# A hybrid recurrent and forget-gated paged-attention layer step with feed-forward layers

A Trainium2 kernel in raw Bass, and a series of changes to it. Each change is traced through the code, then its result is given.

The kernel keeps the activations `X` in SBUF for 1024 prompt columns and 32 sample columns and runs a recurrent block, a feed-forward layer, an attention block over eight pairs of heads, and a second feed-forward layer. Each projection other than the recurrent gates is a job on TensorE: the sync engine loads raw weights into one of two halves of `WR`, ScalarE and VectorE split them into `WH` and `WL`, and VectorE reads the result out of PSUM. In attention, each pair runs 17 units, one for the paged samples and 16 for blocks of the prompt, through logits in `S_ps`, a softmax in two halves of `SB`, transposes in `T_ps` and products in `O_ps`. Many SBUF buffers share bytes at hand-chosen offsets in different phases. Every order between engines comes from counting semaphores, whose expected values are computed from the job, chunk, pair and unit numbers.

## The inputs

The reference program's inputs, by name, type and shape:

~~~text
x_prompt: float32 [1, 1024, 1024]
x_sample: float32 [8, 4, 1024]
cache_k: float32 [20, 128, 16, 64]
cache_v: float32 [20, 128, 16, 64]
cache_logf: float32 [20, 128, 16]
state_lru_h: float32 [1, 8, 1024]
state_lru_conv: float32 [1, 8, 3, 1024]
state_ffn_conv: float32 [2, 8, 2, 3072]
page_table: int32 [8, 2]
norm_a_g: float32 [1, 1024]
w_a_in: float32 [1, 1024, 2048]
conv_a_w: float32 [1, 4, 1024]
conv_a_b: float32 [1, 1024]
w_a_gate: float32 [1, 8, 128, 256]
b_a_gate: float32 [1, 8, 256]
lru_lambda: float32 [1, 1024]
w_a_out: float32 [1, 1024, 1024]
norm_f_g: float32 [2, 1024]
w_f_in: float32 [2, 1024, 6144]
conv_f_w: float32 [2, 3, 3072]
conv_f_b: float32 [2, 3072]
w_f_out: float32 [2, 3072, 1024]
norm_kv_g: float32 [1024]
w_kv: float32 [1024, 2064]
b_forget: float32 [16]
norm_b_g: float32 [1, 1024]
w_q: float32 [1, 1024, 1024]
w_o: float32 [1, 1024, 1024]
norm_out_g: float32 [1024]
~~~

## The kernel

This version passes the check below. Parts that the changes do not touch are left out, as marked.

~~~python
from contextlib import ExitStack
import numpy as np
import concourse.bass as bass
from concourse import mybir
F32 = mybir.dt.float32
F32R = mybir.dt.float32r
BF16 = mybir.dt.bfloat16
I32 = mybir.dt.int32
ALU = mybir.AluOpType
ACT = mybir.ActivationFunctionType
P = 128
D = 1024
KT = D // P
SEQ = 1024
DB, DS = 8, 4
NS = DB * DS
T = SEQ + NS
CH = T // 3
TAIL = SEQ - 2 * CH
NH, HD = 16, 64
NHP = NH // 2
PAST, PAGE = 256, 128
NPG = PAST // PAGE
DF = 3 * D
FT = 6
FSTEPS = DF // P // FT
FJ = 2 * FT + KT
NQB = SEQ // P
WA, WF = 4, 3
EPS = 1e-6
NEG = -3.0e38
SCALE = HD ** -0.5
DK = PAST + NS
UNITS = 1 + 2 * NQB
J_REC, J_BR, J_AOUT, J_F0 = 0, KT, 2 * KT, 3 * KT
J_FG = J_F0 + FSTEPS * FJ
J_QKV = J_FG + 1
J_O = J_QKV + 3 * NHP
J_F1 = J_O + KT
J_END = J_F1 + FSTEPS * FJ
BLOCKS = [7, 0, 6, 1, 5, 2, 4, 3]
UNIT_OF = [None] + [(h, i) for h in range(2) for i in BLOCKS]
KSTEPS = [3] + [1] * 16 + [3, 2]
SLOT_OF_JOB_END = {5: 0, 13: 1, 18: 2}
def hybrid_step_kernel(nc, ins, outs):
    ctx = ExitStack()
    with ctx:
        base = (nc.sbuf_base + 31) // 32 * 32
        end = [base]
        def at(name, shape, dt, offset):
            return nc.alloc_sbuf_tensor_at(name, shape, dt, offset=offset)
# ... lines 52 to 56 left out
        def sem(name):
            return ctx.enter_context(nc.semaphore(name))
        X = at("X", [P, KT, T], F32, region(KT * T))
        XH = at("XH", [P, KT, T], F32R, region(KT * T))
        XL = at("XL", [P, KT, T], F32R, region(KT * T))
        o_y = region(2 * KT * T)
        end_y = o_y + 8 * KT * T
        YH = at("YH", [P, KT, T], F32R, o_y)
        YL = at("YL", [P, KT, T], F32R, o_y + 4 * KT * T)
        WR = at("WR", [P, 2, KT * P], F32, region(2 * KT * P))
        WH = at("WH", [P, 2, KT * P], F32R, region(2 * KT * P))
        WL = at("WL", [P, 2, KT * P], F32R, region(2 * KT * P))
        RS = at("RS", [P, T], F32, region(T))
        o_u = region(2 * T)
        U = at("U", [P, 2, T], F32, o_u)
# ... lines 72 to 78 left out
        def lay(o, name, shape, dt):
            words = int(np.prod(shape[1:]))
            return at(name, shape, dt, o), o + (4 * words + 31) // 32 * 32
        RW = SEQ + WA - 1 + DB * (DS + WA - 1)
        CW = RW - (WA - 1)
# ... lines 84 to 86 left out
        GR = at("GR", [P, 2, T], F32, o); o += 8 * T
        GI = at("GI", [P, 2, T], F32, o); o += 8 * T
        TM = at("TM", [P, 2, T], F32, o); o += 8 * T
        XCH = at("XCH", [P, T], F32R, o); o += 4 * T
        XCL = at("XCL", [P, T], F32R, o); o += 4 * T
        GWH = at("GWH", [P, KT, 2 * P], F32R, o); o += 8 * KT * P
        GWL = at("GWL", [P, KT, 2 * P], F32R, o); o += 8 * KT * P
        assert o <= end_y
        GWR = at("GWR", [P, KT, 2 * P], F32, o_u)
# ... lines 96 to 104 left out
        FYH = at("FYH", [P, FT, T], F32R, o_y)
        FYL = at("FYL", [P, FT, T], F32R, o_y + 4 * FT * T)
        GW = SEQ + WF - 1 + DB * (DS + WF - 1)
        FW = GW - (WF - 1)
# ... lines 109 to 117 left out
        QS = at("QS", [P, T], F32, o); o += 4 * T
        KS = at("KS", [P, T], F32, o); o += 4 * T
        VS = at("VS", [P, T], F32, o); o += 4 * T
        QH = at("QH", [P, SEQ], F32R, o); o += 4 * SEQ
        QL = at("QL", [P, SEQ], F32R, o); o += 4 * SEQ
        KH = at("KH", [P, SEQ], F32R, o); o += 4 * SEQ
        KL = at("KL", [P, SEQ], F32R, o); o += 4 * SEQ
        VH = at("VH", [P, NQB, P], F32R, o); o += 4 * SEQ
        VL = at("VL", [P, NQB, P], F32R, o); o += 4 * SEQ
        SB = at("SB", [P, 2, SEQ], F32, o); o += 8 * SEQ
        o_p = o
        PTH = at("PTH", [P, 2, SEQ], F32R, o); o += 8 * SEQ
        PTL = at("PTL", [P, 2, SEQ], F32R, o); o += 8 * SEQ
        NF = at("NF", [P, SEQ], F32, o); o += 4 * SEQ
        DFc = at("DFc", [P, DK], F32, o); o += 4 * DK
        SEL = at("SEL", [P, 2 * NS], F32, o); o += 8 * NS
        QD = at("QD", [P, DB, 2, DS], F32, o); o += 8 * NS
        assert o <= end_y
        CC = at("CC", [P, DB, PAST], F32, o_u)
        QXd = at("QXd", [P, DB, DB * 2 * DS + 2 * DS], F32, o_c)
        QX = QXd[:, :, :].rearrange("p a b -> p (a b)")[:, 0:2 * NS * DB].rearrange("p (b c) -> p b c", b=DB)
        DM = at("DM", [2 * NS, DK], F32, o_c + 4 * 576)
        VN = at("VN", [NS, P], F32, o_p + 12 * SEQ)
        PTD = at("PTD", [P, 3 * 2 * NS], F32, o_p + 12 * SEQ + 4 * 256)
        C0 = at("C0", [P, DK], F32, o_p)
        C1 = at("C1", [P, DK], F32, o_p + 4 * DK)
        CN = at("CN", [NS, DK], F32, o_p + 8 * DK)
        LP = at("LP", [P, NPG, DB, NH], F32, o_p + 12 * DK)
        LNX = at("LNX", [NS, DB, NH], F32, o_p + 12 * DK + 4 * 256)
        ON16 = at("ON16", [NH, SEQ], F32, o_p + 12 * DK + 4 * 384)
        o_t = o_c + 4 * 864
        nmax = at("nmax", [P, UNITS], F32, o_t)
        lsum = at("lsum", [P, UNITS], F32, o_t + 4 * 32)
        linv = at("linv", [P, UNITS], F32, o_t + 4 * 64)
        bfg = at("bfg", [NH, 1], F32, o_t + 4 * 96)
        identB = at("identB", [P, P], BF16, o_t + 4 * 128)
        maskB = at("maskB", [P, P], BF16, o_t + 4 * 192)
        psum = ctx.enter_context(nc.psum_tensor("psum", [P, 8, 512], F32))
        def acc(slot):
            return psum[:, 3 * slot:3 * slot + 3, 0:CH]
        S_ps = psum[:, 3:5, :].rearrange("p a b -> p (a b)")
        T_ps = psum[:, 5:7, :].rearrange("p a b -> p (a b)")
        O_ps = psum[:, 7, :]
        gain_ld, ones_ld, const_ld, gw_ld = sem("gain_ld"), sem("ones_ld"), sem("const_ld"), sem("gw_ld")
        x_ld = [sem(f"x_ld{n}") for n in range(KT)]
        raw_ld = [sem("raw_ld0"), sem("raw_ld1")]
        w_gained, w_hi, w_ready = sem("w_gained"), sem("w_hi"), sem("w_ready")
        job_done, acc_read = sem("job_done"), sem("acc_read")
        x_hi, x_lo, sq_done, sq_sum = sem("x_hi"), sem("x_lo"), sem("sq_done"), sem("sq_sum")
        ms_done, sqrt_done, rstd_ready = sem("ms_done"), sem("sqrt_done"), sem("rstd_ready")
# ... lines 168 to 176 left out
        f_pad, f_par, f_win, f_rows = sem("f_pad"), sem("f_par"), sem("f_win"), sem("f_rows")
        f_c1, f_c2, f_c3, f_gelu = sem("f_c1"), sem("f_c2"), sem("f_c3"), sem("f_gelu")
        h_done, h_hi, h_lo, f_out = sem("h_done"), sem("h_hi"), sem("h_lo"), sem("f_out")
        b_const, fg_one, fg_step, fg_act = sem("b_const"), sem("fg_one"), sem("fg_step"), sem("fg_act")
        lf_ready, lf_out, nf_out = sem("lf_ready"), sem("lf_out"), sem("nf_out")
        lnt, lnx, df_mm, df_rd, qx_zero = sem("lnt"), sem("lnx"), sem("df_mm"), sem("df_rd"), sem("qx_zero")
        nf_ld, sel_ld = sem("nf_ld"), sem("sel_ld")
        cc_ld = [sem(f"cc_ld{b}") for b in range(DB)]
        q_hi, q_lo, k_hi, k_lo, qd_done = sem("q_hi"), sem("q_lo"), sem("k_hi"), sem("k_lo"), sem("qd_done")
        v_t, v_hi, v_lo, vn_rd = sem("v_t"), sem("v_hi"), sem("v_lo"), sem("vn_rd")
        qk_done, s_read, e_done, rl_done = sem("qk_done"), sem("s_read"), sem("e_done"), sem("rl_done")
        p_norm, t_done, pt_hi, pt_lo = sem("p_norm"), sem("t_done"), sem("pt_hi"), sem("pt_lo")
        pv_done, o_read, k_out, v_out = sem("pv_done"), sem("o_read"), sem("k_out"), sem("v_out")
        o_hi, o_lo, res_mid, res_done = sem("o_hi"), sem("o_lo"), sem("res_mid"), sem("res_done")
        yo_done, y_out = sem("yo_done"), sem("y_out")
        def wait(eng, s, v):
            if not isinstance(v, int) or v > 0:
                eng.wait_ge(s, v)
        def fixed(first, per, step):
            return (first + per * step, 0, 0) if isinstance(step, int) else (first, per, step)
        def shape_of(J):
            for f in (J_F0, J_F1):
                if f <= J < f + FSTEPS * FJ:
                    return (KT * P if (J - f) % FJ < 2 * FT else FT * P), False
            if J == J_FG:
                return KT * NH, True
            return KT * P, J_QKV <= J < J_O
        def load_weights(sp, src, first, per=0, step=0):
            first, per, step = fixed(first, per, step)
            J, par, (n, _) = first + per * step, first % 2, shape_of(first)
            wait(sp, w_ready, J - 1)
            sp.dma_start(WR[:, par, 0:n], src).then_inc(raw_ld[par], 16)
        def hi_weights(act, first, per=0, step=0):
# ... lines 210 to 215 left out
            else:
                act.wait_ge(raw_ld[par], 16 * (first // 2 + 1 + per // 2 * step))
            wait(act, job_done, J - 1)
            nc.scalar.activation(WH[:, par, 0:n], WR[:, par, 0:n], ACT.Copy).then_inc(w_hi, 1)
        def lo_weights(dve, first, per=0, step=0):
            first, per, step = fixed(first, per, step)
            if first >= J_END:
                return
            J, par, (n, _) = first + per * step, first % 2, shape_of(first)
            dve.wait_ge(w_hi, J + 1)
            nc.vector.tensor_tensor(WL[:, par, 0:n], WR[:, par, 0:n], WH[:, par, 0:n].bitcast(F32),
                                    ALU.subtract).then_inc(w_ready, 1)
# ... lines 228 to 236 left out
        def job(pe, first, per, step, xh, xl, nk=KT, before_k=None, after_k=None, m=P):
            J, par = first + per * step, first % 2
            pe.wait_ge(w_ready, J + 1)
            wait(pe, acc_read, J - 1)
            for k in range(nk):
                if before_k:
                    before_k(k)
                mm = k_step(k, par, par, xh, xl, nk, m)
                if k == nk - 1:
                    mm.then_inc(job_done, 1)
                if after_k:
                    after_k(k)
        def square_to(d):
            return RS[:, :] if d == 0 else U[:, d % 2, :]
# ... lines 251 to 268 left out
        def add_square(pool, p, d):
            pool.wait_ge(sq_done, KT * p + d + 1)
            if d >= 2:
                pool.wait_ge(sq_sum, 7 * p + d - 1)
            nc.gpsimd.tensor_tensor(RS[:, :], RS[:, :], square_to(d), ALU.add).then_inc(sq_sum, 1)
        def sum_squares(pool, p):
            for d in range(1, KT):
                add_square(pool, p, d)
        PIECES = [(6, 0, 512), (7, 512, SEQ), (6, SEQ, T)]
# ... lines 278 to 294 left out
        def thirds(x):
            return x.rearrange("p (a b) -> p a b", a=3)
        def windows(x, start, rows):
            return x[:, start:start + DB * rows].rearrange("p (b r) -> p b r", r=rows)
# ... lines 299 to 308 left out
        def scaled(dve, slot, out):
            return nc.vector.tensor_tensor(thirds(out), acc(slot), thirds(RS[:, :]), ALU.mult)
        def i_times_xc(pool, n):
            pool.wait_ge(gate_rd, 6 * (n + 1))
            nc.gpsimd.tensor_tensor(GI[:, n % 2, :], GI[:, n % 2, :], XC[:, n % 2, 0:T],
                                    ALU.mult).then_inc(ix_done, 1)
        block = ctx.enter_context(nc.Block())
        @block.sync
        def _(sp):
# ... lines 318 to 328 left out
            sp.dma_start(ident[:, :], ins["ident"]).then_inc(const_ld, 16)
            sp.dma_start(ptab[:, :], ins["pages"]).then_inc(const_ld, 16)
            sp.wait_ge(sq_sum, 7)
            sp.dma_start(GWR[:, :, :], ins["wg"]).then_inc(gw_ld, 16)
# ... lines 333 to 344 left out
            def ffn(L, step):
                first, fs = (J_F0, J_F1)[L], L * FSTEPS + step
                wait(sp, f_c3, 2 * FT * fs)
                sp.dma_start(fpar[:, :, :], ins["fpar"][L, step]).then_inc(f_par, 16)
                sp.dma_start(fst[:, :, :, :], ins["fst"][L, step]).then_inc(f_par, 16)
# ... lines 350 to 360 left out
            ffn(0, FSTEPS - 1)
            load_weights(sp, ins["wfg"], J_FG)
            load_weights(sp, ins["wqkv"][0, 0], J_QKV)
            sp.wait_ge(job_done, J_FG)
            sp.wait_ge(f_out, 32 * FSTEPS)
            for dst, name in ((C0, "c0"), (C1, "c1"), (CN, "cn"), (DM, "dm"), (bfg, "bfg"),
                              (identB, "ident16"), (maskB, "mask16")):
                sp.dma_start(dst[:, :], ins[name]).then_inc(b_const, 16)
            sp.wait_ge(const_ld, 80)
            page = [sp.value_load(ptab[0:1, j:j + 1], min_val=0, max_val=ins["clf"].shape[0] - 1)
                    for j in range(DB * NPG)]
            for b in range(DB):
                for g in range(NPG):
                    sp.dma_start(LP[:, g, b, :], ins["clf"][page[NPG * b + g]]).then_inc(b_const, 16)
            sp.wait_ge(sq_sum, 7 * 3)
            def load_cache(name, hp):
                for b in range(DB):
                    for g in range(NPG):
                        sp.dma_start(CC[:, b, g * PAGE:(g + 1) * PAGE],
                                     ins[name][page[NPG * b + g], hp]).then_inc(cc_ld[b], 16)
            load_cache("ck", 0)
            sp.dma_start(SEL[:, :], ins["sel"][0]).then_inc(sel_ld, 16)
            load_weights(sp, ins["wqkv"][0, 1], J_QKV + 1)
            load_weights(sp, ins["wqkv"][0, 2], J_QKV + 2)
            sp.wait_ge(lf_ready, 1)
            sp.dma_start(outs["logf"], VS[0:NH, :]).then_inc(lf_out, 16)
            sp.wait_ge(fg_step, 4)
            sp.dma_start(ins["nf"], KS[0:NH, 0:SEQ]).then_inc(nf_out, 16)
            sp.wait_ge(nf_out, 16)
            load_weights(sp, ins["wqkv"][1, 0], J_QKV + 3)
            sp.wait_ge(acc_read, J_QKV + 2)
            sp.dma_start(outs["k"][0], KS[:, :]).then_inc(k_out, 16)
            def pair(c, t):
                hp, u0, last = c + 2 * t, UNITS * c + 2 * UNITS * t, c == NHP - 1
                sp.wait_ge(acc_read, J_QKV + 3 * c + 3 + 6 * t)
                sp.dma_start(outs["v"][hp], VS[:, :]).then_inc(v_out, 16)
                wait(sp, s_read, u0)
                sp.dma_start(NF[:, :], ins["nf"][2 * hp, :].partition_broadcast(P)).then_inc(nf_ld, 16)
                if not last:
                    load_weights(sp, ins["wqkv"][hp + 1, 1], J_QKV + 3 * c + 4, 6, t)
                sp.wait_ge(qk_done, u0 + 1)
                load_cache("cv", hp)
                if not last:
                    sp.dma_start(SEL[:, :], ins["sel"][hp + 1]).then_inc(sel_ld, 16)
                    load_weights(sp, ins["wqkv"][hp + 1, 2], J_QKV + 3 * c + 5, 6, t)
                    sp.wait_ge(pv_done, u0 + 1)
                    load_cache("ck", hp + 1)
                sp.wait_ge(s_read, u0 + 1 + NQB)
                sp.dma_start(NF[:, :], ins["nf"][2 * hp + 1, :].partition_broadcast(P)).then_inc(nf_ld, 16)
                if c == NHP - 2:
                    load_weights(sp, ins["wo"][0], J_O)
                elif not last:
                    load_weights(sp, ins["wqkv"][hp + 2, 0], J_QKV + 3 * c + 6, 6, t)
                if not last:
                    sp.wait_ge(acc_read, J_QKV + 3 * c + 5 + 6 * t)
                    sp.dma_start(outs["k"][hp + 1], KS[:, :]).then_inc(k_out, 16)
# ... lines 417 to 433 left out
        def _(pool):
            nc.gpsimd.memset(RB[:, :, 0:WA - 1], 0.0).then_inc(a_pad, 1)
            nc.gpsimd.memset(aS[:, :, :, 0:1], 0.0).then_inc(a_pad, 1)
            sum_squares(pool, 0)
            pool.wait_ge(const_ld, 80)
            def conv_rows(n):
                wait(pool, xc_done, 2 * (n - 1))
                nc.gpsimd.tensor_copy(windows(RB[:, n % 2, :], WA - 1 + SEQ, DS + WA - 1)[:, :, 0:WA - 1],
                                      cst[:, n, :, :]).then_inc(a_win, 1)
            conv_rows(0)
            conv_rows(1)
            for n in range(KT):
                pool.wait_ge(acc_read, J_REC + n + 1)
                nc.gpsimd.tensor_copy(cop[:, n, :], RB[:, n % 2, SEQ:SEQ + WA - 1]).then_inc(a_rows, 1)
                nc.gpsimd.tensor_copy(cos[:, n, :, :],
                                      windows(RB[:, n % 2, :], WA - 1 + SEQ, DS + WA - 1)[:, :, DS:]
# ... lines 450 to 456 left out
            sum_squares(pool, 1)
            pool.wait_ge(job_done, J_F0)
            nc.gpsimd.memset(GB[:, 0:WF - 1], 0.0).then_inc(f_pad, 1)
            def gain(first, per=0, t=0):
                par, (n, _) = first % 2, shape_of(first)
                w = WR[:, par, 0:n].rearrange("p (k m) -> p k m", k=KT)
                g = gains[:, 3 if first >= J_QKV and (first - J_QKV) % 3 == 0 else 2, :]
                pool.wait_ge(raw_ld[par], 16 * (first // 2 + 1 + per // 2 * t))
                nc.gpsimd.tensor_tensor(w, w, g.unsqueeze(2).to_broadcast([P, KT, n // KT]),
                                        ALU.mult).then_inc(w_gained, 1)
            for d in range(1, KT):
                if d >= KT - 2:
                    gain(J_FG + d - (KT - 2))
                add_square(pool, 2, d)
            nc.gpsimd.memset(ON16[:, :], 1.0).then_inc(fg_one, 1)
            gain(J_QKV + 1)
            gain(J_QKV + 2)
            gain(J_QKV + 3)
            def pair(c, t):
                for r in (4, 5, 6):
                    if J_QKV + 3 * c + r < J_O:
                        gain(J_QKV + 3 * c + r, 6, t)
            over_pairs(pool, pair)
            sum_squares(pool, 3)
            pool.wait_ge(job_done, J_F1)
            nc.gpsimd.memset(GB[:, 0:WF - 1], 0.0).then_inc(f_pad, 1)
            sum_squares(pool, 4)
        @block.scalar
        def _(act):
# ... lines 486 to 492 left out
            for func, n in ((ACT.Exp, 1), (ACT.Ln, 2)):
                act.wait_ge(lam_step, n)
                nc.scalar.activation(clam[:, :, 0], clam[:, :, 0], func,
                                     bias=(0.0 if func == ACT.Exp else cvec[:, 1:2])).then_inc(lam_step, 1)
            act.wait_ge(gw_ld, 16)
            nc.scalar.activation(GWH[:, :, :], GWR[:, :, :], ACT.Copy).then_inc(gw_hi, 1)
# ... lines 499 to 522 left out
            def y_split_hi(n):
                act.wait_ge(y_done, n + 1)
                nc.scalar.activation(YH[:, n, :], U[:, n % 2, :], ACT.Copy).then_inc(y_hi, 1)
# ... lines 526 to 550 left out
            def conv_rows(f):
                nc.scalar.activation(windows(GB[:, :], WF - 1 + SEQ, DS + WF - 1)[:, :, 0:WF - 1],
                                     fst[:, f, :, :], ACT.Copy).then_inc(f_win, 1)
            def ffn(L, step, last):
# ... lines 555 to 557 left out
                for j in range(FJ):
                    f = j // 2
                    F = L * FSTEPS * FT + f + FT * step
# ... lines 561 to 594 left out
            def pair(c, t):
                hp, u0 = c + 2 * t, UNITS * c + 2 * UNITS * t
                def jq(r):
                    return J_QKV + 3 * c + r, 6, t
                wait(act, qk_done, u0)
                act.wait_ge(acc_read, J_QKV + 3 * c + 2 + 6 * t)
                nc.scalar.activation(QH[:, :], QS[:, 0:SEQ], ACT.Copy).then_inc(q_hi, 1)
                nc.scalar.activation(KH[:, :], KS[:, 0:SEQ], ACT.Copy).then_inc(k_hi, 1)
                wait(act, pv_done, u0)
                act.wait_ge(v_t, 1 + 2 * c + 4 * t)
                nc.scalar.activation(VH[:, :, :].rearrange("p a b -> p (a b)"), T_ps[:, 0:SEQ],
                                     ACT.Copy).then_inc(v_hi, 1)
                act.wait_ge(v_t, 2 + 2 * c + 4 * t)
                nc.scalar.activation(VN[:, :], O_ps[0:NS, 0:P], ACT.Copy).then_inc(vn_rd, 1)
                if c < NHP - 1:
                    hi_weights(act, *jq(4))
                for v in range(UNITS + 2):
                    if v < UNITS:
                        rows, n = (2 * NS, DK) if v == 0 else (P, P * (UNIT_OF[v][1] + 1))
                        act.wait_ge(s_read, u0 + v + 1)
                        nc.scalar.activation(SB[0:rows, v % 2, 0:n], SB[0:rows, v % 2, 0:n], ACT.Exp,
                                             bias=nmax[0:rows, v:v + 1], scale=-1.0,
                                             accum_out=lsum[0:rows, v:v + 1]).then_inc(e_done, 1)
                    if v == 1:
                        act.wait_ge(t_done, u0 + v)
                        nc.scalar.activation(PTD[:, 0:4 * NS], T_ps[:, 0:4 * NS], ACT.Copy)
                        nc.scalar.activation(PTD[0:NS, 4 * NS:6 * NS], T_ps[0:NS, 4 * NS:6 * NS],
                                             ACT.Copy).then_inc(pt_hi, 1)
                    elif 2 <= v <= UNITS:
                        n = P * (UNIT_OF[v - 1][1] + 1)
                        act.wait_ge(t_done, u0 + v)
                        act.wait_ge(pv_done, u0 + max(v - 2, 1))
                        nc.scalar.activation(PTH[:, (v - 1) % 2, 0:n], T_ps[:, 0:n],
                                             ACT.Copy).then_inc(pt_hi, 1)
                    if v >= 2:
                        act.wait_ge(pv_done, u0 + v - 1)
                        if v == 2:
                            for h in range(2):
                                rows = slice(HD * h, HD * (h + 1))
                                o_d = O_ps[rows, 0:2 * NS].rearrange("p (b h j) -> p b h j", h=2, j=DS)
                                last_ = nc.scalar.activation(
                                    X[rows, hp, SEQ:T].rearrange("p (b j) -> p b j", j=DS),
                                    o_d[:, :, h, :], ACT.Copy)
                            last_.then_inc(o_read, 1)
                        else:
                            h, i = UNIT_OF[v - 2]
                            nc.scalar.activation(X[HD * h:HD * (h + 1), hp, P * i:P * (i + 1)],
                                                 O_ps[0:HD, 0:P], ACT.Copy).then_inc(o_read, 1)
                    if v == 6 and c < NHP - 1:
                        hi_weights(act, *jq(5))
                    if v == 14 and c < NHP - 1:
                        hi_weights(act, *jq(6))
# ... lines 647 to 660 left out
        def _(pe):
            def stream_ready(p):
                return lambda k: pe.wait_ge(x_lo, KT * p + k + 1)
# ... lines 664 to 677 left out
            for J in range(J_F0):
# ... lines 679 to 685 left out
                else:
                    job(pe, J, 0, 0, YH, YL,
                        before_k=(lambda k: pe.wait_ge(y_lo, k + 1)) if J == J_AOUT else None)
            def ffn(L, step, head=False):
                first = (J_F0, J_F1)[L]
# ... lines 691 to 695 left out
                for d in range(KT):
                    hidden = (lambda k: pe.wait_ge(h_lo, L * FSTEPS * FT + k + 1 + FT * step)) if d == 0 else None
                    job(pe, first + 2 * FT + d, FJ, step, FYH, FYL, nk=FT, before_k=hidden)
            def ffn_layer(L):
# ... lines 700 to 707 left out
            job(pe, J_QKV + 1, 0, 0, XH, XL)
            pe.wait_ge(lf_ready, 1)
            pe.wait_ge(sqrt_done, 9)
            nc.tensor.transpose(O_ps[0:NS, 0:NH], VS[0:NH, SEQ:T], ident[0:NH, 0:NH]).then_inc(lnt, 1)
            job(pe, J_QKV + 2, 0, 0, XH, XL)
            pe.wait_ge(acc_read, J_QKV + 3)
            pe.wait_ge(b_const, 16 * (7 + DB * NPG))
            pe.wait_ge(lnx, 1)
            nc.tensor.matmul(S_ps[:, 0:DK], LP[:, 0, :, :].rearrange("p b h -> p (b h)"), C0[:, :],
                             start=True, stop=False)
            nc.tensor.matmul(S_ps[:, 0:DK], LP[:, 1, :, :].rearrange("p b h -> p (b h)"), C1[:, :],
                             start=False, stop=False)
            nc.tensor.matmul(S_ps[:, 0:DK], LNX[:, :, :].rearrange("p b h -> p (b h)"), CN[:, :],
                             start=False, stop=True).then_inc(df_mm, 1)
            def pair(c, t):
# ... lines 723 to 735 left out
                def values():
                    pe.wait_ge(acc_read, J_QKV + 3 * c + 3 + 6 * t)
                    wait(pe, pt_lo, (UNITS - 1) * (c + 2 * t))
                    wait(pe, o_read, u0)
                    for kb in range(NQB):
                        mm = nc.tensor.transpose(T_ps[:, P * kb:P * (kb + 1)], VS[:, P * kb:P * (kb + 1)],
                                                 ident[:, :])
                    mm.then_inc(v_t, 1)
                    nc.tensor.transpose(O_ps[0:NS, 0:P], VS[:, SEQ:T], ident[:, :]).then_inc(v_t, 1)
                def logits(v):
                    if v > 0 or c > 0:
                        pe.wait_ge(s_read, u0 + v)
                    if v == 0:
                        pe.wait_ge(df_rd, 1)
                        pe.wait_ge(sel_ld, 16 * (c + 1) + 32 * t)
                        pe.wait_ge(qd_done, 4 * (c + 1) + 8 * t)
                        nc.tensor.matmul(S_ps[0:2 * NS, 0:DK], SEL[:, :], DFc[:, :], start=True, stop=False,
# ... lines 753 to 756 left out
                                             start=False, stop=False, skip_group_check=True)
                        nc.tensor.matmul(S_ps[0:2 * NS, PAST:DK], QD[:, :, :, :].rearrange("p b h j -> p (b h j)"),
                                         KS[:, SEQ:T], start=False, stop=True,
                                         skip_group_check=True).then_inc(qk_done, 1)
                        return
                    if v == 1:
                        pe.wait_ge(q_lo, c + 1 + 2 * t)
                        pe.wait_ge(k_lo, c + 1 + 2 * t)
                    h, i = UNIT_OF[v]
                    rows, q, n = slice(HD * h, HD * (h + 1)), slice(P * i, P * (i + 1)), P * (i + 1)
                    for a in range(0, n, 512):
                        b = min(a + 512, n)
                        for x, y, part in ((QH, KH, 0), (QH, KL, 1), (QL, KH, 2)):
                            nc.tensor.matmul(S_ps[:, a:b], x[rows, q], y[rows, a:b], start=(part == 0),
                                             stop=False, skip_group_check=True)
                    nc.tensor.matmul(S_ps[:, n - P:n], identB[:, :], maskB[:, :], start=False, stop=True,
                                     skip_group_check=True).then_inc(qk_done, 1)
                def turn(v):
                    pe.wait_ge(p_norm, u0 + v + 1)
                    if v == 0:
                        pe.wait_ge(v_lo, c + 1 + 2 * t)
                        for g in range(2):
                            nc.tensor.transpose(T_ps[:, 2 * NS * g:2 * NS * (g + 1)],
                                                SB[0:2 * NS, 0, PAGE * g:PAGE * (g + 1)],
                                                ident[0:2 * NS, 0:2 * NS])
                        nc.tensor.transpose(T_ps[0:NS, 4 * NS:6 * NS], SB[0:2 * NS, 0, PAST:DK],
                                            ident[0:2 * NS, 0:2 * NS]).then_inc(t_done, 1)
                        return
                    if v == 1:
                        pe.wait_ge(pt_hi, u0 + 1)
                    else:
                        pe.wait_ge(pt_lo, (UNITS - 1) * c + v - 1 + 2 * (UNITS - 1) * t)
                    for kb in range(UNIT_OF[v][1] + 1):
                        mm = nc.tensor.transpose(T_ps[:, P * kb:P * (kb + 1)],
                                                 SB[:, v % 2, P * kb:P * (kb + 1)], ident[:, :])
                    mm.then_inc(t_done, 1)
                def product(v):
                    if v == 0:
                        pe.wait_ge(pt_hi, u0 + 1)
                        pe.wait_ge(vn_rd, c + 1 + 2 * t)
                        nc.tensor.matmul(O_ps[:, 0:2 * NS], VN[:, :], PTD[0:NS, 4 * NS:6 * NS],
# ... lines 798 to 808 left out
                    h, i = UNIT_OF[v]
                    pe.wait_ge(pt_lo, (UNITS - 1) * c + v + 2 * (UNITS - 1) * t)
                    pe.wait_ge(o_read, u0 + v)
                    cols = slice(HD * h, HD * (h + 1))
                    for kb in range(i + 1):
# ... lines 814 to 838 left out
        def _(dve):
# ... lines 840 to 868 left out
            def branch_y(n):
                dve.wait_ge(br_gelu, n + 1)
                nc.vector.tensor_tensor(U[:, n % 2, :], U[:, n % 2, :], X[:, n, :], ALU.mult).then_inc(y_done, 1)
            def branch_lo(n):
                dve.wait_ge(y_hi, n + 1)
                nc.vector.tensor_tensor(YL[:, n, :], U[:, n % 2, :], YH[:, n, :].bitcast(F32),
                                        ALU.subtract).then_inc(y_lo, 1)
# ... lines 876 to 953 left out
            def ffn(L, step, last):
                first = (J_F0, J_F1)[L]
                def hidden_lo(f):
                    dve.wait_ge(h_hi, L * FSTEPS * FT + f + 1 + FT * step)
                    nc.vector.tensor_tensor(FYL[:, f, :], U[:, f % 2, :], FYH[:, f, :].bitcast(F32),
                                            ALU.subtract).then_inc(h_lo, 1)
                for j in range(FJ):
                    J, slot, f = first + j + FJ * step, (first + j) % 2, j // 2
                    F = L * FSTEPS * FT + f + FT * step
                    dve.wait_ge(job_done, J + 1)
                    if j < 2 * FT and j % 2 == 0:
                        wait(dve, f_rows, 2 * F)
                        scaled_in(dve, slot, GB, WF - 1, DS + WF - 1).then_inc(acc_read, 1)
                        if f > 0:
# ... lines 968 to 981 left out
                        nc.vector.scalar_tensor_tensor(
                            CB[:, c, SEQ:T].rearrange("p (b r) -> p b r", r=DS),
                            windows(GB[:, :], SEQ + 2, DS + 2)[:, :, 0:DS], fpar[:, f, 0:1],
                            windows(CB[:, c, :], SEQ + 2, DS + 2)[:, :, 0:DS],
                            ALU.mult, ALU.add).then_inc(f_c3, 1)
                    elif j < 2 * FT:
                        wait(dve, h_lo, F - 1)
                        scaled(dve, slot, U[:, f % 2, :]).then_inc(acc_read, 1)
                        lo_weights(dve, first + j + 2, FJ, step)
                        dve.wait_ge(f_gelu, F + 1)
                        dve.wait_ge(acc_read, J + 1)
                        nc.vector.tensor_tensor(U[:, f % 2, :], U[:, f % 2, :], CB[:, f % 2, 0:T],
                                                ALU.mult).then_inc(h_done, 1)
# ... lines 995 to 1009 left out
            inverse(dve, 2)
            dve.wait_ge(job_done, J_FG + 1)
            zf, lf = KS[0:NH, :], VS[0:NH, :]
            nc.vector.tensor_tensor(thirds(zf), psum[0:NH, 0:3, 0:CH], thirds(RS[0:NH, :]),
                                    ALU.mult).then_inc(acc_read, 1)
            dve.wait_ge(acc_read, J_FG + 1)
            dve.wait_ge(b_const, 16 * (7 + DB * NPG))
            nc.vector.tensor_scalar(zf, zf, bfg[:, 0:1], None, ALU.add).then_inc(fg_step, 1)
            dve.wait_ge(fg_step, 1)
            nc.vector.scalar_tensor_tensor(lf, zf, -1.0, zf, ALU.mult, ALU.min).then_inc(fg_step, 1)
            dve.wait_ge(fg_act, 2)
            nc.vector.scalar_tensor_tensor(lf, zf, 0.0, lf, ALU.min, ALU.subtract).then_inc(lf_ready, 1)
            dve.wait_ge(lf_ready, 1)
# ... lines 1023 to 1026 left out
            nc.vector.tensor_scalar(KS[0:NH, 0:SEQ], KS[0:NH, 0:SEQ], -1.0 / SCALE, None,
                                    ALU.mult).then_inc(fg_step, 1)
            dve.wait_ge(job_done, J_QKV + 1)
            scaled(dve, J_QKV % 2, QS[:, :]).then_inc(acc_read, 1)
            lo_weights(dve, J_FG + 2)
            lo_weights(dve, J_FG + 3)
            nc.vector.memset(QXd[:, :, :], 0.0).then_inc(qx_zero, 1)
            nc.vector.memset(QD[:, :, :, :], 0.0).then_inc(qx_zero, 1)
            dve.wait_ge(job_done, J_QKV + 2)
            dve.wait_ge(nf_out, 16)
            scaled(dve, (J_QKV + 1) % 2, KS[:, :]).then_inc(acc_read, 1)
            lo_weights(dve, J_FG + 4)
            dve.wait_ge(lnt, 1)
            nc.vector.tensor_copy(LNX[:, :, :], O_ps[0:NS, 0:NH].unsqueeze(1).to_broadcast([NS, DB, NH])
                                  ).then_inc(lnx, 1)
            def v_in(c, t):
                dve.wait_ge(job_done, J_QKV + 3 * c + 3 + 6 * t)
                wait(dve, v_t, 2 * c + 4 * t)
                wait(dve, v_out, 16 * c + 32 * t)
                scaled(dve, (J_QKV + 2) % 2 if c == 0 else 0, VS[:, :]).then_inc(acc_read, 1)
            dve.wait_ge(lf_out, 16)
            v_in(0, 0)
            dve.wait_ge(df_mm, 1)
            nc.vector.tensor_copy(DFc[:, :], S_ps[:, 0:DK]).then_inc(df_rd, 1)
            dve.wait_ge(qx_zero, 2)
            dve.wait_ge(f_out, 32 * FSTEPS)
            def pair(c, t):
                hp, u0 = c + 2 * t, UNITS * c + 2 * UNITS * t
                if c > 0:
                    v_in(c, t)
                dve.wait_ge(q_hi, c + 1 + 2 * t)
                nc.vector.tensor_tensor(QL[:, :], QS[:, 0:SEQ], QH[:, :].bitcast(F32), ALU.subtract
                                        ).then_inc(q_lo, 1)
                for h in range(2):
                    rows = slice(HD * h, HD * (h + 1))
                    q = QS[rows, SEQ:T].rearrange("p (b j) -> p b j", j=DS)
                    nc.vector.tensor_copy(QXd[rows, :, DS * h:DS * (h + 1)], q).then_inc(qd_done, 1)
                    nc.vector.tensor_copy(QD[rows, :, h, :], q).then_inc(qd_done, 1)
                dve.wait_ge(k_hi, c + 1 + 2 * t)
                nc.vector.tensor_tensor(KL[:, :], KS[:, 0:SEQ], KH[:, :].bitcast(F32), ALU.subtract
                                        ).then_inc(k_lo, 1)
                dve.wait_ge(v_hi, c + 1 + 2 * t)
                nc.vector.tensor_tensor(VL[:, :, :].rearrange("p a b -> p (a b)"), T_ps[:, 0:SEQ],
                                        VH[:, :, :].rearrange("p a b -> p (a b)").bitcast(F32), ALU.subtract
                                        ).then_inc(v_lo, 1)
                if c < NHP - 1:
                    lo_weights(dve, J_QKV + 3 * c + 4, 6, t)
                for v in range(UNITS + 1):
                    if v < UNITS:
                        rows, n = (2 * NS, DK) if v == 0 else (P, P * (UNIT_OF[v][1] + 1))
                        dve.wait_ge(qk_done, u0 + v + 1)
                        wait(dve, t_done, u0 + max(v - 1, 0))
                        if v in (1, 1 + NQB):
                            dve.wait_ge(nf_ld, 16 * (2 * c + 1 + (v > 1)) + 64 * t)
                        nc.vector.tensor_tensor_reduce(
                            SB[0:rows, v % 2, 0:n], S_ps[0:rows, 0:n], DM[:, :] if v == 0 else NF[:, 0:n],
                            -SCALE, 3.0e38, ALU.add, ALU.min, nmax[0:rows, v:v + 1]).then_inc(s_read, 1)
                    if v == 6 and c < NHP - 1:
                        dve.wait_ge(job_done, J_QKV + 3 * c + 4 + 6 * t)
                        scaled(dve, 0, QS[:, :]).then_inc(acc_read, 1)
                        lo_weights(dve, J_QKV + 3 * c + 5, 6, t)
                    if v == 14 and c < NHP - 1:
                        dve.wait_ge(job_done, J_QKV + 3 * c + 5 + 6 * t)
                        dve.wait_ge(k_out, 16 * (c + 1) + 32 * t)
                        scaled(dve, 0, KS[:, :]).then_inc(acc_read, 1)
                        lo_weights(dve, J_QKV + 3 * c + 6, 6, t)
                    if v < UNITS:
                        dve.wait_ge(e_done, u0 + v + 1)
                        nc.vector.reciprocal(linv[0:rows, v:v + 1], lsum[0:rows, v:v + 1]).then_inc(rl_done, 1)
                    if v >= 2:
                        m = P * (UNIT_OF[v - 1][1] + 1)
                        dve.wait_ge(pt_hi, u0 + v)
                        dve.wait_ge(pv_done, u0 + max(v - 2, 1))
                        nc.vector.tensor_tensor(PTL[:, (v - 1) % 2, 0:m], T_ps[:, 0:m],
                                                PTH[:, (v - 1) % 2, 0:m].bitcast(F32), ALU.subtract
                                                ).then_inc(pt_lo, 1)
                    if v < UNITS:
                        dve.wait_ge(rl_done, u0 + v + 1)
                        nc.vector.tensor_scalar(SB[0:rows, v % 2, 0:n], SB[0:rows, v % 2, 0:n],
                                                linv[0:rows, v:v + 1], None, ALU.mult).then_inc(p_norm, 1)
            over_pairs(dve, pair)
            lo_weights(dve, J_O + 1)
# ... lines 1109 to 1124 left out
            ffn_layer(1)
            inverse(dve, 4)
            for d in range(KT):
                nc.vector.scalar_tensor_tensor(X[:, d, :], X[:, d, :], gains[:, 5, d:d + 1], RS[:, :],
                                               ALU.mult, ALU.mult).then_inc(yo_done, 1)
def over_pairs(eng, pair):
    for c in range(NHP):
        pair(c, 0)
def _constants():
    keys, t = np.arange(PAST), np.arange(PAGE)
    first = np.where(t[:, None] <= keys[None, :], -1.0 / SCALE, 0.0)
    second = np.where(t[:, None] + PAGE <= keys[None, :], -1.0 / SCALE, 0.0)
    new = np.full((PAGE, NS), -1.0 / SCALE)
    b, j = np.arange(NS) // DS, np.arange(NS) % DS
    own = (b[:, None] == b[None, :]) & (j[:, None] <= j[None, :])
    cn = np.concatenate([np.zeros((NS, PAST)), np.where(own, -1.0 / SCALE, 0.0)], axis=1)
    rb, rj = np.arange(2 * NS) // (2 * DS), np.arange(2 * NS) % DS
    seen = (rb[:, None] == b[None, :]) & (j[None, :] <= rj[:, None])
    dm = np.concatenate([np.zeros((2 * NS, PAST)), np.where(seen, 0.0, NEG)], axis=1)
    row = np.arange(P)
    rh = np.arange(2 * NS) // DS % 2
    sel = np.stack([(row[:, None] // NH == rb[None, :]) & (row[:, None] % NH == 2 * hp + rh[None, :])
                    for hp in range(NHP)])
    q = np.arange(P)
    f = np.float32
    import ml_dtypes
    return {
        "ones": np.full((P, P), 1.0 / D, f), "ident": np.eye(P, dtype=f),
        "cvec": np.tile(np.array([[EPS, 1.0]], f), (P, 1)),
        "ident16": np.eye(P).astype(ml_dtypes.bfloat16),
        "mask16": np.where(q[None, :] > q[:, None], NEG, 0.0).astype(ml_dtypes.bfloat16),
        "c0": np.concatenate([first, new], axis=1).astype(f), "c1": np.concatenate([second, new], axis=1).astype(f),
        "cn": cn.astype(f), "dm": dm.astype(f), "sel": sel.astype(f),
    }
def _tiles(w):
    k, m = w.shape
    return np.ascontiguousarray(w.reshape(k // P, P, m // P, P).transpose(2, 1, 0, 3)).reshape(m // P, P, -1)
def _vec(v):
    v = v.reshape(v.shape[:-1] + (-1, P))
    return np.moveaxis(v, -1, 0)
def kernel(x_prompt, x_sample, cache_k, cache_v, cache_logf, state_lru_h, state_lru_conv, state_ffn_conv,
# ... lines 1166 to 1212 left out
    ins = {n: nc.dram_tensor(f"in_{n}", v.shape, mybir.dt.from_np(v.dtype), kind="ExternalInput").ap()
           for n, v in arrays.items()}
    ins["nf"] = nc.dram_tensor("nf_scratch", (NH, SEQ), F32).ap()
    outs = {n: nc.dram_tensor(f"out_{n}", s, F32, kind="ExternalOutput").ap() for n, s in out_shapes.items()}
# ... lines 1217 to 1219 left out
    def rows(y):
        y = y.reshape(D, T)
        return c(y[:, :SEQ].T), c(y[:, SEQ:].T)
# ... lines 1223 to 1235 left out
~~~

## The check

Each version is built for the chip and then run in the instruction-level simulator with its race detector on. The run must end, and the outputs must be finite and agree with the reference within bounds. A version can fail by a data race (a PSUM bank conflict among them), a semaphore race, a deadlock, NaN or inf, wrong values, a read of memory that it has not written, or a refusal by the build. The simulator fills memory that was never written with NaN and refuses most reads of bytes that still belong to an earlier tile.

## Change 1, to the kernel above

~~~diff
--- before.py
+++ after.py
@@ -985,7 +985,7 @@
                             windows(CB[:, c, :], SEQ + 2, DS + 2)[:, :, 0:DS],
                             ALU.mult, ALU.add).then_inc(f_c3, 1)
                     elif j < 2 * FT:
-                        wait(dve, h_lo, F - 1)
+                        wait(dve, h_hi, F - 1)
                         scaled(dve, slot, U[:, f % 2, :]).then_inc(acc_read, 1)
                         lo_weights(dve, first + j + 2, FJ, step)
                         dve.wait_ge(f_gelu, F + 1)
~~~

The VectorE wait that precedes `scaled` into `U[:, f % 2, :]` now counts `h_hi` instead of `h_lo`, at the same value `F - 1`. Two things are to be checked: whether `hidden_lo`'s read of that half of `U` two blocks earlier is ordered before the overwrite, and whether `h_hi` at `F - 1` covers ScalarE's last read of that half across step and layer boundaries.

`F` is `L * FSTEPS * FT + f + FT * step`, with `FT` = 6 and `FSTEPS` = 4, so chunk `F` overwrites the half of `U` that held chunk `F - 2`. `hidden_lo` runs on VectorE and adds one to `h_lo` per chunk. The kernel above made VectorE itself wait there for `h_lo` at `F - 1` and ended, so the `hidden_lo` of chunk `F - 2` already stands ahead of `scaled` in VectorE's own stream. The Trainium skill's page "VectorE: DVE Perf Modes" names a read after a write as the unfenced case on this engine. Here a write follows a read, and between the two VectorE waits for `acc_read` at `J + 1`, which its own later `scaled_in` of chunk `F` raises, so the read comes first.

`hidden_lo` of chunk `F - 2` waits for `h_hi` at `F - 1` before it uses that chunk's `FYH`. The new wait therefore names exactly ScalarE's split of the chunk being overwritten. At `f` = 0 of a later step, chunk `F - 2` is `f` = 4 of the step before, on the same half because 6 is even. Layer 1 starts at `F` = 24 and waits for 23. For `F` of 0 or 1, the wait asks for at most 0 and holds nothing back, as it did with `h_lo`.

Verdict: it passes the check.

Result: the version passed the check.

## Change 2, to the kernel above

~~~diff
--- before.py
+++ after.py
@@ -1030,7 +1030,7 @@
             scaled(dve, J_QKV % 2, QS[:, :]).then_inc(acc_read, 1)
             lo_weights(dve, J_FG + 2)
             lo_weights(dve, J_FG + 3)
-            nc.vector.memset(QXd[:, :, :], 0.0).then_inc(qx_zero, 1)
+            nc.vector.memset(QX[:, :, :], 0.0).then_inc(qx_zero, 1)
             nc.vector.memset(QD[:, :, :, :], 0.0).then_inc(qx_zero, 1)
             dve.wait_ge(job_done, J_QKV + 2)
             dve.wait_ge(nf_out, 16)
~~~

The zeroing memset on VectorE now covers the view `QX`, the first `2 * NS * DB` columns, rather than all of `QXd`. Two things are to be checked: whether every column that the per-pair copies into `QXd` write lies within the span of `QX`, and whether no matmul reads a byte of `QXd` that neither the memset nor those copies have written.

`QXd` has 8 rows of `DB * 2 * DS + 2 * DS` = 72 columns, 576 in all, and `QX` is its first `2 * NS * DB` = 512 columns seen as 8 rows of 64. The copies write `QXd[rows, :, DS * h:DS * (h + 1)]`, which is columns 72b + 4h to 72b + 4h + 3. The largest, at b = 7 and h = 1, is 504 + 7 = 511. Every copied column therefore lies in the span that the memset zeroes, and `dve.wait_ge(qx_zero, 2)` still orders the copies after both memsets.

The sample logits land in `S_ps[0:2 * NS, ...]`, 64 rows, and `dm` and `sel` give sequence b the rows from 8b on. Column 72b is column 8b of row b in `QX`, because 72b = 64b + 8b, so the 64-column rows of `QX` put each query where those tables expect it. A row of `QXd` has 72 columns and holds its queries at 0 to 7 for every b, which fits neither. The operands are the rows of `QX`, all inside the 512 zeroed columns. Columns 512 to 575 are not written and not read.

Verdict: it passes the check.

Result: the version passed the check.

## Change 3, to the kernel above

This one passes the check and is taken as given; a later change starts from it.

~~~diff
--- before.py
+++ after.py
@@ -145,6 +145,7 @@
         LP = at("LP", [P, NPG, DB, NH], F32, o_p + 12 * DK)
         LNX = at("LNX", [NS, DB, NH], F32, o_p + 12 * DK + 4 * 256)
         ON16 = at("ON16", [NH, SEQ], F32, o_p + 12 * DK + 4 * 384)
+        maskF = at("maskF", [P, P], F32, o_p + 12 * DK + 4 * (384 + SEQ))
         o_t = o_c + 4 * 864
         nmax = at("nmax", [P, UNITS], F32, o_t)
         lsum = at("lsum", [P, UNITS], F32, o_t + 4 * 32)
@@ -158,6 +159,9 @@
         S_ps = psum[:, 3:5, :].rearrange("p a b -> p (a b)")
         T_ps = psum[:, 5:7, :].rearrange("p a b -> p (a b)")
         O_ps = psum[:, 7, :]
+        def turned(d):
+            first = 6 if d % 2 == 0 else 0
+            return psum[:, first:first + 2, :].rearrange("p a b -> p (a b)")
         gain_ld, ones_ld, const_ld, gw_ld = sem("gain_ld"), sem("ones_ld"), sem("const_ld"), sem("gw_ld")
         x_ld = [sem(f"x_ld{n}") for n in range(KT)]
         raw_ld = [sem("raw_ld0"), sem("raw_ld1")]
@@ -180,7 +184,8 @@
         b_const, fg_one, fg_step, fg_act = sem("b_const"), sem("fg_one"), sem("fg_step"), sem("fg_act")
         lf_ready, lf_out, nf_out = sem("lf_ready"), sem("lf_out"), sem("nf_out")
         lnt, lnx, df_mm, df_rd, qx_zero = sem("lnt"), sem("lnx"), sem("df_mm"), sem("df_rd"), sem("qx_zero")
-        nf_ld, sel_ld = sem("nf_ld"), sem("sel_ld")
+        nf_ld, sel_ld, mask_ready = sem("nf_ld"), sem("sel_ld"), sem("mask_ready")
+        logits_seen, probs_seen = sem("logits_seen"), sem("probs_seen")
         cc_ld = [sem(f"cc_ld{b}") for b in range(DB)]
         q_hi, q_lo, k_hi, k_lo, qd_done = sem("q_hi"), sem("q_lo"), sem("k_hi"), sem("k_lo"), sem("qd_done")
         v_t, v_hi, v_lo, vn_rd = sem("v_t"), sem("v_hi"), sem("v_lo"), sem("vn_rd")
~~~

## Change 4, on top of change 3

This one passes the check and is taken as given; some later changes start from it.

~~~diff
--- before.py
+++ after.py
@@ -159,9 +159,6 @@
         S_ps = psum[:, 3:5, :].rearrange("p a b -> p (a b)")
         T_ps = psum[:, 5:7, :].rearrange("p a b -> p (a b)")
         O_ps = psum[:, 7, :]
-        def turned(d):
-            first = 6 if d % 2 == 0 else 0
-            return psum[:, first:first + 2, :].rearrange("p a b -> p (a b)")
         gain_ld, ones_ld, const_ld, gw_ld = sem("gain_ld"), sem("ones_ld"), sem("const_ld"), sem("gw_ld")
         x_ld = [sem(f"x_ld{n}") for n in range(KT)]
         raw_ld = [sem("raw_ld0"), sem("raw_ld1")]
~~~

## Change 5, on top of change 4

~~~diff
--- before.py
+++ after.py
@@ -31,6 +31,7 @@
 NEG = -3.0e38
 SCALE = HD ** -0.5
 DK = PAST + NS
+B_CONSTS = 6 + DB * NPG
 UNITS = 1 + 2 * NQB
 J_REC, J_BR, J_AOUT, J_F0 = 0, KT, 2 * KT, 3 * KT
 J_FG = J_F0 + FSTEPS * FJ
@@ -194,6 +195,10 @@
         def wait(eng, s, v):
             if not isinstance(v, int) or v > 0:
                 eng.wait_ge(s, v)
+        def wait_apart(eng, s, v, seen):
+            eng.wait_ge(s, v)
+            if not isinstance(v, int):
+                eng.sem_inc(seen, 1)
         def fixed(first, per, step):
             return (first + per * step, 0, 0) if isinstance(step, int) else (first, per, step)
         def shape_of(J):
@@ -366,7 +371,7 @@
             sp.wait_ge(job_done, J_FG)
             sp.wait_ge(f_out, 32 * FSTEPS)
             for dst, name in ((C0, "c0"), (C1, "c1"), (CN, "cn"), (DM, "dm"), (bfg, "bfg"),
-                              (identB, "ident16"), (maskB, "mask16")):
+                              (maskF, "mask")):
                 sp.dma_start(dst[:, :], ins[name]).then_inc(b_const, 16)
             sp.wait_ge(const_ld, 80)
             page = [sp.value_load(ptab[0:1, j:j + 1], min_val=0, max_val=ins["clf"].shape[0] - 1)
@@ -471,6 +476,10 @@
                     gain(J_FG + d - (KT - 2))
                 add_square(pool, 2, d)
             nc.gpsimd.memset(ON16[:, :], 1.0).then_inc(fg_one, 1)
+            pool.wait_ge(b_const, 16 * B_CONSTS)
+            pool.wait_ge(const_ld, 80)
+            nc.gpsimd.tensor_copy(identB[:, :], ident[:, :]).then_inc(mask_ready, 1)
+            nc.gpsimd.tensor_copy(maskB[:, :], maskF[:, :]).then_inc(mask_ready, 1)
             gain(J_QKV + 1)
             gain(J_QKV + 2)
             gain(J_QKV + 3)
@@ -713,7 +722,7 @@
             nc.tensor.transpose(O_ps[0:NS, 0:NH], VS[0:NH, SEQ:T], ident[0:NH, 0:NH]).then_inc(lnt, 1)
             job(pe, J_QKV + 2, 0, 0, XH, XL)
             pe.wait_ge(acc_read, J_QKV + 3)
-            pe.wait_ge(b_const, 16 * (7 + DB * NPG))
+            pe.wait_ge(b_const, 16 * B_CONSTS)
             pe.wait_ge(lnx, 1)
             nc.tensor.matmul(S_ps[:, 0:DK], LP[:, 0, :, :].rearrange("p b h -> p (b h)"), C0[:, :],
                              start=True, stop=False)
@@ -762,6 +771,7 @@
                                          skip_group_check=True).then_inc(qk_done, 1)
                         return
                     if v == 1:
+                        pe.wait_ge(mask_ready, 2)
                         pe.wait_ge(q_lo, c + 1 + 2 * t)
                         pe.wait_ge(k_lo, c + 1 + 2 * t)
                     h, i = UNIT_OF[v]
@@ -774,9 +784,9 @@
                     nc.tensor.matmul(S_ps[:, n - P:n], identB[:, :], maskB[:, :], start=False, stop=True,
                                      skip_group_check=True).then_inc(qk_done, 1)
                 def turn(v):
-                    pe.wait_ge(p_norm, u0 + v + 1)
                     if v == 0:
                         pe.wait_ge(v_lo, c + 1 + 2 * t)
+                        wait_apart(pe, p_norm, u0 + v + 1, probs_seen)
                         for g in range(2):
                             nc.tensor.transpose(T_ps[:, 2 * NS * g:2 * NS * (g + 1)],
                                                 SB[0:2 * NS, 0, PAGE * g:PAGE * (g + 1)],
@@ -788,6 +798,7 @@
                         pe.wait_ge(pt_hi, u0 + 1)
                     else:
                         pe.wait_ge(pt_lo, (UNITS - 1) * c + v - 1 + 2 * (UNITS - 1) * t)
+                    pe.wait_ge(p_norm, u0 + v + 1)
                     for kb in range(UNIT_OF[v][1] + 1):
                         mm = nc.tensor.transpose(T_ps[:, P * kb:P * (kb + 1)],
                                                  SB[:, v % 2, P * kb:P * (kb + 1)], ident[:, :])
@@ -1015,7 +1026,7 @@
             nc.vector.tensor_tensor(thirds(zf), psum[0:NH, 0:3, 0:CH], thirds(RS[0:NH, :]),
                                     ALU.mult).then_inc(acc_read, 1)
             dve.wait_ge(acc_read, J_FG + 1)
-            dve.wait_ge(b_const, 16 * (7 + DB * NPG))
+            dve.wait_ge(b_const, 16 * B_CONSTS)
             nc.vector.tensor_scalar(zf, zf, bfg[:, 0:1], None, ALU.add).then_inc(fg_step, 1)
             dve.wait_ge(fg_step, 1)
             nc.vector.scalar_tensor_tensor(lf, zf, -1.0, zf, ALU.mult, ALU.min).then_inc(fg_step, 1)
@@ -1076,10 +1087,10 @@
                 for v in range(UNITS + 1):
                     if v < UNITS:
                         rows, n = (2 * NS, DK) if v == 0 else (P, P * (UNIT_OF[v][1] + 1))
-                        dve.wait_ge(qk_done, u0 + v + 1)
                         wait(dve, t_done, u0 + max(v - 1, 0))
                         if v in (1, 1 + NQB):
                             dve.wait_ge(nf_ld, 16 * (2 * c + 1 + (v > 1)) + 64 * t)
+                        wait_apart(dve, qk_done, u0 + v + 1, logits_seen)
                         nc.vector.tensor_tensor_reduce(
                             SB[0:rows, v % 2, 0:n], S_ps[0:rows, 0:n], DM[:, :] if v == 0 else NF[:, 0:n],
                             -SCALE, 3.0e38, ALU.add, ALU.min, nmax[0:rows, v:v + 1]).then_inc(s_read, 1)
@@ -1130,7 +1141,11 @@
                 nc.vector.scalar_tensor_tensor(X[:, d, :], X[:, d, :], gains[:, 5, d:d + 1], RS[:, :],
                                                ALU.mult, ALU.mult).then_inc(yo_done, 1)
 def over_pairs(eng, pair):
-    for c in range(NHP):
+    pair(0, 0)
+    with eng.Fori(0, (NHP - 4) // 2) as t:
+        pair(1, t)
+        pair(2, t)
+    for c in range(NHP - 3, NHP):
         pair(c, 0)
 def _constants():
     keys, t = np.arange(PAST), np.arange(PAGE)
@@ -1149,12 +1164,10 @@
                     for hp in range(NHP)])
     q = np.arange(P)
     f = np.float32
-    import ml_dtypes
     return {
         "ones": np.full((P, P), 1.0 / D, f), "ident": np.eye(P, dtype=f),
         "cvec": np.tile(np.array([[EPS, 1.0]], f), (P, 1)),
-        "ident16": np.eye(P).astype(ml_dtypes.bfloat16),
-        "mask16": np.where(q[None, :] > q[:, None], NEG, 0.0).astype(ml_dtypes.bfloat16),
+        "mask": np.where(q[None, :] > q[:, None], NEG, 0.0).astype(f),
         "c0": np.concatenate([first, new], axis=1).astype(f), "c1": np.concatenate([second, new], axis=1).astype(f),
         "cn": cn.astype(f), "dm": dm.astype(f), "sel": sel.astype(f),
     }
~~~

Pairs 1 to 4 move into a `Fori` loop, GpSimd builds `identB` and `maskB` from `ident` and `maskF`, and the `p_norm` and `qk_done` waits are reordered, some through `wait_apart`. Two things are to be checked: whether the `mask_ready` wait in `logits` orders every matmul on `maskB` after its copy, and whether counts in `c` and `t` match the unrolled ones on every engine.

GpSimd's copies follow `pool.wait_ge(b_const, 16 * B_CONSTS)`. `B_CONSTS` is 6 + 16 = 22, and the sync engine issues six constants, `maskF` among them, and 16 pages into `LP`, so the count reaches 352. Each copy adds one to `mask_ready`. In `logits`, `v` = 0 returns before any use of `maskB`, and `v` = 1 waits for 2, so the first matmul on `maskB` and every later one follow both copies.

`over_pairs` runs pair 0, then `c` = 1 and 2 for `t` = 0 and 1, then 5, 6 and 7, and `hp` is `c + 2 * t`. Every printed count grows by two pairs per `t`: 34 for `u0`, 64 for `nf_ld`, 8 for `qd_done`, 6 jobs. At `c` = 2, `t` = 1, `u0` is 34 + 34 = 68 = 17 * 4. Six jobs leave the parity in `WR` and the choice of gain modulo 3 unchanged. The cases `c == 0`, `c == NHP - 2` and `c == NHP - 1` lie outside the loop.

The reordered waits have no data instruction between them, so the same conditions precede each use. `logits_seen` and `probs_seen` are counted and never awaited.

Verdict: it passes the check.

Result: the version passed the check.

## Change 6, on top of change 2

~~~diff
--- before.py
+++ after.py
@@ -134,9 +134,9 @@
         QD = at("QD", [P, DB, 2, DS], F32, o); o += 8 * NS
         assert o <= end_y
         CC = at("CC", [P, DB, PAST], F32, o_u)
+        QX = at("QX", [P, DB, DB * 2 * DS], F32, o_c)
         QXd = at("QXd", [P, DB, DB * 2 * DS + 2 * DS], F32, o_c)
-        QX = QXd[:, :, :].rearrange("p a b -> p (a b)")[:, 0:2 * NS * DB].rearrange("p (b c) -> p b c", b=DB)
-        DM = at("DM", [2 * NS, DK], F32, o_c + 4 * 576)
+        DM = at("DM", [2 * NS, DK], F32, o_c + 4 * 512)
         VN = at("VN", [NS, P], F32, o_p + 12 * SEQ)
         PTD = at("PTD", [P, 3 * 2 * NS], F32, o_p + 12 * SEQ + 4 * 256)
         C0 = at("C0", [P, DK], F32, o_p)
@@ -145,13 +145,12 @@
         LP = at("LP", [P, NPG, DB, NH], F32, o_p + 12 * DK)
         LNX = at("LNX", [NS, DB, NH], F32, o_p + 12 * DK + 4 * 256)
         ON16 = at("ON16", [NH, SEQ], F32, o_p + 12 * DK + 4 * 384)
-        o_t = o_c + 4 * 864
-        nmax = at("nmax", [P, UNITS], F32, o_t)
-        lsum = at("lsum", [P, UNITS], F32, o_t + 4 * 32)
-        linv = at("linv", [P, UNITS], F32, o_t + 4 * 64)
-        bfg = at("bfg", [NH, 1], F32, o_t + 4 * 96)
-        identB = at("identB", [P, P], BF16, o_t + 4 * 128)
-        maskB = at("maskB", [P, P], BF16, o_t + 4 * 192)
+        nmax = at("nmax", [P, UNITS], F32, o_s)
+        lsum = at("lsum", [P, UNITS], F32, o_s + 4 * 32)
+        linv = at("linv", [P, UNITS], F32, o_s + 4 * 64)
+        bfg = at("bfg", [NH, 1], F32, o_s + 4 * 96)
+        identB = at("identB", [P, P], BF16, o_s + 4 * 128)
+        maskB = at("maskB", [P, P], BF16, o_s + 4 * 192)
         psum = ctx.enter_context(nc.psum_tensor("psum", [P, 8, 512], F32))
         def acc(slot):
             return psum[:, 3 * slot:3 * slot + 3, 0:CH]
~~~

`QX` becomes its own tensor at `o_c`, `DM` moves down to `o_c + 4 * 512`, and `nmax`, `lsum`, `linv`, `bfg`, `identB` and `maskB` move to `o_s`. Two things are to be checked: whether the bytes at `o_s` hold nothing else live while those six are in use, and whether no access through `QXd` reaches the bytes it now shares with `DM`.

The six moved tensors take 256 words from `o_s`: 17 columns each at words 0, 32 and 64, `bfg` at 96, and 64 words each for `identB` and `maskB` at 128 and 192. They do not overlap one another, and what decides lies at `o_c`. There `DM` starts at word 512. The copies through `QXd` end at column 7 * 72 + 7 = 511, and the memset covers the 512 columns of `QX`, so neither reaches `DM`.

`QX` and `QXd` are now two allocated tensors over the same bytes, where `QX` had been a view of `QXd`. VectorE first zeroes all 512 columns under the name `QX`. In pair 0, `nc.vector.tensor_copy(QXd[rows, :, DS * h:DS * (h + 1)], q)` then writes columns 72b to 72b + 7 under the name `QXd`. TensorE waits for `qd_done` at 4 and takes the 64-column rows of `QX` for the 64 sample rows of logits. The first row already holds eight columns that belong to `QXd`.

The simulator refuses that read of `QX`. A chip knows only addresses, and this overlay would by itself give it the right values.

Verdict: it reads memory that it has not written, or goes out of bounds.

Result: the version read memory that it had not written, or went out of bounds.

~~~text
RuntimeError: Attempt to read data for sbuf tensor QX_108 (id: 65) accessed memory that's potentially conflicting with
  - QXd_109 (line 51, 
~~~

## Change 7, on top of change 4

~~~diff
--- before.py
+++ after.py
@@ -31,6 +31,7 @@
 NEG = -3.0e38
 SCALE = HD ** -0.5
 DK = PAST + NS
+B_CONSTS = 6 + DB * NPG
 UNITS = 1 + 2 * NQB
 J_REC, J_BR, J_AOUT, J_F0 = 0, KT, 2 * KT, 3 * KT
 J_FG = J_F0 + FSTEPS * FJ
@@ -194,6 +195,10 @@
         def wait(eng, s, v):
             if not isinstance(v, int) or v > 0:
                 eng.wait_ge(s, v)
+        def wait_apart(eng, s, v, seen):
+            eng.wait_ge(s, v)
+            if not isinstance(v, int):
+                eng.sem_inc(seen, 1)
         def fixed(first, per, step):
             return (first + per * step, 0, 0) if isinstance(step, int) else (first, per, step)
         def shape_of(J):
@@ -366,7 +371,7 @@
             sp.wait_ge(job_done, J_FG)
             sp.wait_ge(f_out, 32 * FSTEPS)
             for dst, name in ((C0, "c0"), (C1, "c1"), (CN, "cn"), (DM, "dm"), (bfg, "bfg"),
-                              (identB, "ident16"), (maskB, "mask16")):
+                              (maskF, "mask")):
                 sp.dma_start(dst[:, :], ins[name]).then_inc(b_const, 16)
             sp.wait_ge(const_ld, 80)
             page = [sp.value_load(ptab[0:1, j:j + 1], min_val=0, max_val=ins["clf"].shape[0] - 1)
@@ -471,6 +476,10 @@
                     gain(J_FG + d - (KT - 2))
                 add_square(pool, 2, d)
             nc.gpsimd.memset(ON16[:, :], 1.0).then_inc(fg_one, 1)
+            pool.wait_ge(b_const, 16 * B_CONSTS)
+            pool.wait_ge(const_ld, 80)
+            nc.gpsimd.tensor_copy(identB[:, :], ident[:, :]).then_inc(mask_ready, 1)
+            nc.gpsimd.tensor_copy(maskB[:, :], maskF[:, :]).then_inc(mask_ready, 1)
             gain(J_QKV + 1)
             gain(J_QKV + 2)
             gain(J_QKV + 3)
@@ -713,7 +722,7 @@
             nc.tensor.transpose(O_ps[0:NS, 0:NH], VS[0:NH, SEQ:T], ident[0:NH, 0:NH]).then_inc(lnt, 1)
             job(pe, J_QKV + 2, 0, 0, XH, XL)
             pe.wait_ge(acc_read, J_QKV + 3)
-            pe.wait_ge(b_const, 16 * (7 + DB * NPG))
+            pe.wait_ge(b_const, 16 * B_CONSTS)
             pe.wait_ge(lnx, 1)
             nc.tensor.matmul(S_ps[:, 0:DK], LP[:, 0, :, :].rearrange("p b h -> p (b h)"), C0[:, :],
                              start=True, stop=False)
@@ -774,9 +783,9 @@
                     nc.tensor.matmul(S_ps[:, n - P:n], identB[:, :], maskB[:, :], start=False, stop=True,
                                      skip_group_check=True).then_inc(qk_done, 1)
                 def turn(v):
-                    pe.wait_ge(p_norm, u0 + v + 1)
                     if v == 0:
                         pe.wait_ge(v_lo, c + 1 + 2 * t)
+                        wait_apart(pe, p_norm, u0 + v + 1, probs_seen)
                         for g in range(2):
                             nc.tensor.transpose(T_ps[:, 2 * NS * g:2 * NS * (g + 1)],
                                                 SB[0:2 * NS, 0, PAGE * g:PAGE * (g + 1)],
@@ -788,6 +797,7 @@
                         pe.wait_ge(pt_hi, u0 + 1)
                     else:
                         pe.wait_ge(pt_lo, (UNITS - 1) * c + v - 1 + 2 * (UNITS - 1) * t)
+                    pe.wait_ge(p_norm, u0 + v + 1)
                     for kb in range(UNIT_OF[v][1] + 1):
                         mm = nc.tensor.transpose(T_ps[:, P * kb:P * (kb + 1)],
                                                  SB[:, v % 2, P * kb:P * (kb + 1)], ident[:, :])
@@ -1015,7 +1025,7 @@
             nc.vector.tensor_tensor(thirds(zf), psum[0:NH, 0:3, 0:CH], thirds(RS[0:NH, :]),
                                     ALU.mult).then_inc(acc_read, 1)
             dve.wait_ge(acc_read, J_FG + 1)
-            dve.wait_ge(b_const, 16 * (7 + DB * NPG))
+            dve.wait_ge(b_const, 16 * B_CONSTS)
             nc.vector.tensor_scalar(zf, zf, bfg[:, 0:1], None, ALU.add).then_inc(fg_step, 1)
             dve.wait_ge(fg_step, 1)
             nc.vector.scalar_tensor_tensor(lf, zf, -1.0, zf, ALU.mult, ALU.min).then_inc(fg_step, 1)
@@ -1076,10 +1086,10 @@
                 for v in range(UNITS + 1):
                     if v < UNITS:
                         rows, n = (2 * NS, DK) if v == 0 else (P, P * (UNIT_OF[v][1] + 1))
-                        dve.wait_ge(qk_done, u0 + v + 1)
                         wait(dve, t_done, u0 + max(v - 1, 0))
                         if v in (1, 1 + NQB):
                             dve.wait_ge(nf_ld, 16 * (2 * c + 1 + (v > 1)) + 64 * t)
+                        wait_apart(dve, qk_done, u0 + v + 1, logits_seen)
                         nc.vector.tensor_tensor_reduce(
                             SB[0:rows, v % 2, 0:n], S_ps[0:rows, 0:n], DM[:, :] if v == 0 else NF[:, 0:n],
                             -SCALE, 3.0e38, ALU.add, ALU.min, nmax[0:rows, v:v + 1]).then_inc(s_read, 1)
@@ -1130,7 +1140,11 @@
                 nc.vector.scalar_tensor_tensor(X[:, d, :], X[:, d, :], gains[:, 5, d:d + 1], RS[:, :],
                                                ALU.mult, ALU.mult).then_inc(yo_done, 1)
 def over_pairs(eng, pair):
-    for c in range(NHP):
+    pair(0, 0)
+    with eng.Fori(0, (NHP - 4) // 2) as t:
+        pair(1, t)
+        pair(2, t)
+    for c in range(NHP - 3, NHP):
         pair(c, 0)
 def _constants():
     keys, t = np.arange(PAST), np.arange(PAGE)
@@ -1149,12 +1163,10 @@
                     for hp in range(NHP)])
     q = np.arange(P)
     f = np.float32
-    import ml_dtypes
     return {
         "ones": np.full((P, P), 1.0 / D, f), "ident": np.eye(P, dtype=f),
         "cvec": np.tile(np.array([[EPS, 1.0]], f), (P, 1)),
-        "ident16": np.eye(P).astype(ml_dtypes.bfloat16),
-        "mask16": np.where(q[None, :] > q[:, None], NEG, 0.0).astype(ml_dtypes.bfloat16),
+        "mask": np.where(q[None, :] > q[:, None], NEG, 0.0).astype(f),
         "c0": np.concatenate([first, new], axis=1).astype(f), "c1": np.concatenate([second, new], axis=1).astype(f),
         "cn": cn.astype(f), "dm": dm.astype(f), "sel": sel.astype(f),
     }
~~~

Pairs 1 to 4 move into a `Fori` loop, GpSimd copies `ident` and `maskF` into `identB` and `maskB`, and the `p_norm` and `qk_done` waits are reordered. Two things are to be checked: whether `turn` and the VectorE softmax step wait for the right counts in each iteration, and whether the TensorE matmul on `identB` and `maskB` is ordered after both GpSimd copies.

VectorE adds 17 to `p_norm` and 16 to `pt_lo` per pair, and `u0` is `UNITS * c + 2 * UNITS * t`. At `c` = 2, `t` = 1 the bases are 34 + 34 = 68 and 32 + 32 = 64, which are 17 and 16 times `hp` = 4. `qk_done` in the softmax step uses the same `u0`. In `turn` and in that step waits change places with no data instruction between them, and nothing awaits the counts that `wait_apart` adds, so each transpose and each `tensor_tensor_reduce` still follows the same conditions.

No TensorE line waits for `mask_ready`. GpSimd issues both copies and then `gain(J_QKV + 1)` and `gain(J_QKV + 2)`. The Trainium skill's "GPSIMD Engine Reference" has each core finish its share of one instruction before the next, and completion needs all eight cores, so a finished gain implies finished copies. `gain` rewrites `WR` in place, and the version it starts from passes the check, race detector and values both, so ScalarE's read of `WR` follows it. `lo_weights` waits for `w_hi`, and `job(pe, J_QKV + 2, 0, 0, XH, XL)` waits for `w_ready`. That job precedes every `logits`, so `identB` and `maskB` are complete.

Verdict: it passes the check.

Result: the version passed the check.
